# A change to a kernel

A Trainium2 kernel in Tile. Each change is traced through the code before it is run; then its result is given, and at the end why.

## The inputs

From the reference program:

~~~python
D_MODEL = 1024
BATCH = 1
SEQ = 256
DEPTH = 2
RWKV_HEADS = 8
RWKV_HEAD_DIM = 64
RWKV_WIDTH = RWKV_HEADS * RWKV_HEAD_DIM
DECAY_LORA = 64
ICLR_LORA = 64
GATE_LORA = 128
RWKV_GN_EPS = 64e-5
RWKV_COLS = 3 * RWKV_WIDTH + DECAY_LORA + ICLR_LORA + GATE_LORA
RWKV_SPLITS = (RWKV_WIDTH, 2 * RWKV_WIDTH, 3 * RWKV_WIDTH, 3 * RWKV_WIDTH + DECAY_LORA, 3 * RWKV_WIDTH + DECAY_LORA + ICLR_LORA)
NSA_Q_HEADS = 8
NSA_KV_HEADS = 2
NSA_GROUP = NSA_Q_HEADS // NSA_KV_HEADS
NSA_HEAD_DIM = 64
NSA_WIDTH = NSA_Q_HEADS * NSA_HEAD_DIM
CMP_STRIDE = 16
CMP_BLOCK = 2 * CMP_STRIDE
CMP_HIDDEN = 256
SEL_BLOCK = 64
SEL_TOPK = 16
WINDOW = 512
Q_BLOCK = 128
FORCE_SCORE = 1e4
NEG_INF = -1e30
ROPE_THETA = 500000.0
ROPE_DIM = NSA_HEAD_DIM // 4
KV_COLS = 6 * NSA_KV_HEADS * NSA_HEAD_DIM
NSA_GATE_COLS = 3 * NSA_Q_HEADS
MERGE_COLS = 2 * D_MODEL
IN_COLS = RWKV_COLS + NSA_WIDTH + KV_COLS + NSA_GATE_COLS + MERGE_COLS
N_EXPERTS = 16
N_GROUPS = 4
TOP_K = 2
D_EXPERT = 512
~~~

The reference program's inputs, by name, type and shape:

~~~text
x: float32 [1, 256, 1024]
c: float32 [1, 1024]
w_ada: float32 [2, 1024, 6144]
b_ada: float32 [2, 6144]
norm_g: float32 [2, 2, 1024]
w_in: float32 [2, 1024, 5144]
b_in: float32 [2, 5144]
rwkv_mu: float32 [2, 1792]
rwkv_w0: float32 [2, 512]
rwkv_w2: float32 [2, 64, 512]
rwkv_a0: float32 [2, 512]
rwkv_a2: float32 [2, 64, 512]
rwkv_g2: float32 [2, 128, 512]
rwkv_k_k: float32 [2, 512]
rwkv_k_a: float32 [2, 512]
rwkv_r_k: float32 [2, 8, 64]
rwkv_gn_g: float32 [2, 512]
rwkv_gn_b: float32 [2, 512]
qk_norm_g: float32 [2, 4, 64]
cmp_pos: float32 [2, 2, 32, 64]
cmp_w1: float32 [2, 2, 2048, 256]
cmp_w2: float32 [2, 2, 256, 64]
w_up_rwkv: float32 [2, 512, 1024]
w_up_nsa: float32 [2, 512, 1024]
w_out: float32 [2, 1024, 1024]
router_w: float32 [1024, 16]
router_b: float32 [16]
exp_w_gate: float32 [2, 16, 1024, 512]
exp_w_up: float32 [2, 16, 1024, 512]
exp_w_down: float32 [2, 16, 512, 1024]
~~~

## The kernel

This version passes the check below. Parts that the changes do not touch are left out, as marked.

~~~python
import itertools
import math
from contextlib import ExitStack, contextmanager
import numpy as np
import concourse.bass as bass
import concourse.tile as tile
from concourse import mybir
from concourse._compat import with_exitstack
F32 = mybir.dt.float32
F32R = mybir.dt.float32r
I32 = mybir.dt.int32
AF = mybir.ActivationFunctionType
ALU = mybir.AluOpType
AX = mybir.AxisListType
T = 256
D = 1024
L = 2
NK = D // 128
NE = 16
NPAIR = NE // 2
ORDER = (0, 1, 6, 7, 2, 3, 4, 5)
CAP = 64
LATER = 0
PW = (2,)
STEPS = "a p0 p1 a i0 a i1 k c0 a b p2 a i2 c1 h a p3 a i3 c2 a c3 a q z m4 r"
MS, MP, MQ = 0, 0, 0
XB = 4
RA_N, RB_N, RC_N = 3, 5, 7
NEG = -1e30
TINY = float(np.finfo(np.float32).tiny)
DEC = 0.5 * math.exp(-0.5)
GELU_C = math.sqrt(2.0 / math.pi)
MAGIC = float(0x5F3759DF)
V_ADA, V_NG, V_BIN, V_MU, V_W0, V_A0, V_KK, V_KA, V_RK, V_GNG, V_GNB, V_BM, V_C = (
    0, 48, 64, 78, 92, 96, 100, 104, 108, 112, 116, 120, 136)
NV = 144
C_ID, C_B64, C_TRI, C_SM, C_AM, C_CM, C_B8, C_LM = 0, 128, 256, 384, 640, 896, 1024, 1152
C_BM, C_DJ, C_IO, C_RM, C_LOW, C_COS, C_SIN, C_CC, C_CS, C_RI = (
    1536, 1552, 1560, 1816, 2072, 2088, 2104, 2120, 2128, 2136)
C_ST = 2138
NCST = 2170
R_B, R_G = 0, 1304
NR = 1304 + 256
M_WA, M_G2, M_C2, M_CP, M_WG = 0, 512, 1024, 1280, 1312
NM = 1312 + 192
def _rope(pos):
    inv = np.power(np.float32(500000.0), -np.arange(8, dtype=np.float32) * np.float32(2.0) / np.float32(16))
    ang = pos.astype(np.float32)[:, None] * inv[None, :].astype(np.float32)
    return np.cos(ang).astype(np.float32), np.sin(ang).astype(np.float32)
def _constants():
# ... lines 51 to 81 left out
    c[:32, C_CC:C_CC + 8] = np.tile(co, (2, 1))
    c[:32, C_CS:C_CS + 8] = np.tile(si, (2, 1))
# ... lines 84 to 88 left out
def tile_trunk(ctx: ExitStack, tc: tile.TileContext, a: dict, layers=L, dump=None):
# ... lines 90 to 92 left out
    cst = ctx.enter_context(tc.tile_pool(name="cst", bufs=1))
    ringa = ctx.enter_context(tc.tile_pool(name="ringa", bufs=RA_N, reuse_waits="tile"))
    ringd = ctx.enter_context(tc.tile_pool(name="ringd", bufs=1, reuse_waits="tile"))
    lay = ctx.enter_context(tc.tile_pool(name="lay", bufs=1))
    tn = ctx.enter_context(tc.tile_pool(name="tn", bufs=2))
    phase = {}
    def psum_phase(name, **bufs):
        if phase:
            phase["stack"].close()
        phase["stack"] = ExitStack()
        phase["pool"] = phase["stack"].enter_context(
            tc.tile_pool(name="ps" + name, bufs=2, space=bass.MemoryType.PSUM, reuse_waits="tile"))
        phase["bufs"] = bufs
    def ps(tag):
        return phase["pool"].tile([128, 512], F32, name="ps_" + tag, tag=tag, bufs=phase["bufs"][tag])
    C = cst.tile([128, NCST], F32, name="C")
    ac.dma_start(C[:, 0:128], a["cst"][:, 0:128])
    ident = C[:, C_ID:C_ID + 128]
    ones = cst.tile([128, 128], F32, name="ones")
    ve.memset(ones, 1.0)
    mhalf = cst.tile([128, 1], F32, name="mhalf")
    ve.memset(mhalf, -0.5)
    xT = cst.tile([128, NK, T], F32, name="xT")
    rw = cst.tile([128, NK * NE + NE], F32, name="rw")
    @contextmanager
    def later(n):
        tc.cur_priority += n
        yield
        tc.cur_priority -= n
    def load(name, *idx, pool=None):
        w = (pool or ringa).tile([128, 2048], F32, name="w", tag="w")
        src = a[name]
        for i in idx:
            src = src[i]
        sp.dma_start(w, src)
        return w
    def rsqrt_n(x, n, pool, parts=128):
        it = pool.tile([128, n], I32, name="rs_i", tag=f"rs_i{n}")[:parts]
        h = pool.tile([128, n], F32, name="rs_h", tag=f"rs_h{n}")[:parts]
        t = pool.tile([128, n], F32, name="rs_t", tag=f"rs_t{n}")[:parts]
# ... lines 133 to 136 left out
        for i in range(3):
            ve.tensor_mul(t, y, y)
            ve.tensor_mul(t, t, h)
            y2 = pool.tile([128, n], F32, name="rs_y", tag=f"rs_y{n}_{i % 2}")[:parts]
# ... lines 141 to 143 left out
    def rsqrt(x, n, pool, parts=128):
        if n not in PW:
            return rsqrt_n(x, n, pool, parts)
        y = pool.tile([128, n], F32, name="rs", tag=f"rs{n}")[:parts]
        po.tensor_tensor(y, x, mhalf[:parts].to_broadcast([parts, n]), op=ALU.pow)
        return y
    def bc(ap, shape):
        return ap.to_broadcast(shape)
    def load_vec(l):
        v = lay.tile([128, NV], F32, name="vec", tag="vec", bufs=2)
        ac.dma_start(v, a["vec"][l])
        return v
    def ada_begin(v):
        cs = lay.tile([128, NK], F32, name="cs", tag="cs")
        ac.activation(cs, v[:, V_C:V_C + 8], AF.Tanh, scale=0.5)
        ve.tensor_scalar(cs, cs, 0.5, 0.5, op0=ALU.mult, op1=ALU.add)
        ve.tensor_mul(cs, cs, v[:, V_C:V_C + 8])
        return cs
    def ada_piece(l, ci, mod, v, crow):
        for r in range(2):
            w = load("ada", l, ci, r, pool=ringd).rearrange("p (j k) -> p j k", j=2)
            for j in range(2):
                o = 4 * ci + 2 * r + j
                ve.tensor_tensor_reduce(w[:, j, :], w[:, j, :], crow, 1.0, 0.0, op0=ALU.mult, op1=ALU.add,
                                        accum_out=mod[:, o:o + 1])
        ve.tensor_add(mod[:, ci * 4:ci * 4 + 4], mod[:, ci * 4:ci * 4 + 4], v[:, V_ADA + ci * 4:V_ADA + ci * 4 + 4])
    def sumsq(p, d, sq):
        ac.activation(sq, xT[:, d, :], AF.Square)
        for tt in range(2):
            pe.matmul(p[:, tt * 128:tt * 128 + 128], lhsT=sq[:, tt * 128:tt * 128 + 128], rhs=ones,
                      start=(d == 0 and tt == 0), stop=(d == NK - 1), skip_group_check=True)
    def norm_rs(p):
        ms = tn.tile([128, 2], F32, name="ms", tag="ms")
        ve.tensor_scalar(ms, p[:, 0:256:128], 1.0 / D, 1e-6, op0=ALU.mult, op1=ALU.add)
        return rsqrt(ms, 2, tn)
    def norm_gain(v, which, mod, sc0):
        G = tn.tile([128, NK], F32, name="ng", tag="ng")
        ve.scalar_tensor_tensor(G, mod[:, sc0:sc0 + 8], 1.0, v[:, V_NG + 8 * which:V_NG + 8 * which + 8],
                                op0=ALU.add, op1=ALU.mult)
        return G
    def rs_rows(rs):
        rx = tn.tile([128, 2, 128], F32, name="rx", tag="rx", bufs=1)
        ve.tensor_copy(rx, bc(rs.unsqueeze(2), [128, 2, 128]))
        pr = ps("tr")
        for tt in range(2):
            pe.transpose(pr[:, tt * 128:tt * 128 + 128], rx[:, tt, :], ident)
        r = lay.tile([128, T], F32, name="rsb", tag="rsb")
        ac.activation(r, pr[:, 0:T], AF.Copy)
        return r
    def norm_apply(hT, pr, G, mod, sh0):
        for k in range(NK):
            h = hT[:, k, 0:T]
            ve.scalar_tensor_tensor(h, xT[:, k, :], G[:, k:k + 1], pr[:, 0:T], op0=ALU.mult, op1=ALU.mult)
            ac.activation(h, h, AF.Identity, bias=mod[:, sh0 + k:sh0 + k + 1])
    def split(hi, lo, x):
        ac.activation(hi, x, AF.Copy)
        ve.tensor_sub(lo, x, hi.bitcast(F32))
    def split_w(pool, w):
        wh, wl = [pool.tile([128, NK, 128], F32R, name=f"w2{i}", tag=f"w2{i}") for i in range(2)]
        split(wh, wl, w)
        return wh, wl
    def mm3(out, w2, x2, ks=range(NK)):
        for k in ks:
            for i, j in ((0, 0), (1, 0), (0, 1)):
                pe.matmul(out, lhsT=w2[i][:, k, :], rhs=x2[j][:, k, :], start=(k == ks[0] and not (i or j)),
                          stop=(k == ks[-1] and j == 1), skip_group_check=True)
    persist = {}
    psum_phase("A0", mm=2, tr=2, rw=2, sq=1, rc=1)
    v = load_vec(0)
    sp.dma_start(xT, a["x"])
    cs = ada_begin(v)
    pss = ps("sq")
    for k in range(NK):
        sq = tn.tile([128, T], F32, name="nt1", tag="nt1")
        sumsq(pss, k, sq)
    persist["pr"] = rs_rows(norm_rs(pss))
    mod = lay.tile([128, 48], F32, name="mod", tag="mod", bufs=2)
    with tc.tile_pool(name="start", bufs=8, reuse_waits="tile") as start:
        csx = start.tile([128, NK, 32], F32, name="csx", tag="csx", bufs=1)
        ve.tensor_copy(csx, bc(cs.unsqueeze(2), [128, NK, 32]))
        part = start.tile([128, 1], F32, name="part", tag="part", bufs=1)
        ve.memset(part, 1.0 / 32)
        for ci in range(4):
            p = ps("mm")
            for r in range(2):
                w = load("ada0", ci, r, pool=start)
                for j in range(4):
                    pe.matmul(p[32 * j:32 * j + 32, :], lhsT=csx[:, 4 * r + j], rhs=w[:, 512 * j:512 * j + 512],
                              start=(r == 0), stop=(r == 1), skip_group_check=True)
            rows_ = start.tile([128, 512], F32, name="adar", tag="adar", bufs=2)
            ac.activation(rows_, p, AF.Copy)
            p = ps("tr")
            for j in range(4):
                pe.matmul(p[:, j:j + 1], lhsT=rows_[:, 128 * j:128 * j + 128], rhs=part, start=True, stop=True)
            ve.tensor_add(mod[:, ci * 4:ci * 4 + 4], p[:, 0:4], v[:, V_ADA + ci * 4:V_ADA + ci * 4 + 4])
    persist["mod"], persist["vec"] = mod, v
    sp.dma_start(C[:, 128:], a["cst"][:, 128:])
    for l in range(layers):
        mod, v = persist["mod"], persist["vec"]
        todo = [(l, ci, mod, v) for ci in range(4, 12)]
        if l + 1 < layers:
            mod2, v2 = lay.tile([128, 48], F32, name="mod", tag="mod", bufs=2), load_vec(l + 1)
            persist["mod"], persist["vec"] = mod2, v2
            todo += [(l + 1, ci, mod2, v2) for ci in range(4)]
        hT = lay.tile([128, NK, T + 1], F32, name="hT", tag="hT")
        norm_apply(hT, persist["pr"], norm_gain(v, 0, mod, 8), mod, 0)
        dump(f"h{l}", hT[:, :, 0:T])
        P = ExitStack()
        wk = P.enter_context(tc.tile_pool(name=f"wk{l}", bufs=1, reuse_waits="tile"))
        row = wk.tile([128, NR], F32, name="row")
        mis = wk.tile([128, NM], F32, name="mis")
# ... lines 255 to 259 left out
        hv = wk.tile([128, 8], F32, name="hv")
        ve.tensor_scalar(hv, v[:, V_W0:V_W0 + 8], 0.5, None, op0=ALU.mult)
        hka = wk.tile([128, 8], F32, name="hka")
        ve.tensor_scalar(hka[:, 0:4], v[:, V_KA:V_KA + 4], 0.5, None, op0=ALU.mult)
        ve.tensor_scalar(hka[:, 4:8], v[:, V_KA:V_KA + 4], -0.5, 1.0, op0=ALU.mult, op1=ALU.add)
        omu = wk.tile([128, 28], F32, name="omu")
        ve.tensor_scalar(omu[:, 0:14], v[:, V_MU:V_MU + 14], -1.0, 1.0, op0=ALU.mult, op1=ALU.add)
        ve.tensor_mul(omu[:, 14:28], omu[:, 0:14], v[:, V_BIN:V_BIN + 14])
        hbm = wk.tile([128, 16], F32, name="hbm")
        ve.tensor_scalar(hbm, v[:, V_BM:V_BM + 16], 0.5, None, op0=ALU.mult)
        yaT = wk.tile([128, 4, T], F32, name="yaT")
        ybT = wk.tile([128, 4, T], F32, name="ybT")
        win = persist.pop("win", {})
        def wcol(ci, l=l, win=win):
            if ci not in win:
                win[ci] = load("win", l, ci).rearrange("p (k n) -> p k n", k=NK)
            return win[ci]
        NA = ExitStack()
        nka = NA.enter_context(tc.tile_pool(name=f"nka{l}", bufs=1, reuse_waits="tile", side="right"))
        RP = ExitStack()
        rk3 = RP.enter_context(tc.tile_pool(name=f"ri{l}", bufs=1, reuse_waits="tile", side="right"))
        rk2 = RP.enter_context(tc.tile_pool(name=f"rk{l}", bufs=1, reuse_waits="tile", side="right"))
        RQ = ExitStack()
        rk1 = RQ.enter_context(tc.tile_pool(name=f"rp{l}", bufs=1, reuse_waits="tile"))
        def rt(shape, name, bufs=1, dt=F32):
            return (rk3 if name in ("Xs", "TT", "Tm", "Al") else rk2).tile([128] + shape, dt, name=name, tag=name, bufs=bufs)
        def rp(shape, name, bufs=1, dt=F32):
            return rk1.tile([128] + shape, dt, name=name, tag=name, bufs=bufs)
        def proj(col, j, out):
            ci, o = col
            w = wcol(ci)
            p = ps("mm")
            for k in range(NK):
                pe.matmul(p[:, 0:T], lhsT=w[:, k, o:o + 128], rhs=hT[:, k, 0:T], start=(k == 0), stop=(k == NK - 1))
            pb = rp([T + 1], "pb", 2)
            po.memset(pb[:, 0:1], 0.0)
            ac.activation(pb[:, 1:T + 1], p[:, 0:T], AF.Identity, bias=v[:, V_BIN + j:V_BIN + j + 1])
            t = rp([T], "pbt")
            ac.activation(t, p[:, 0:T], AF.Identity, scale=omu[:, j:j + 1], bias=omu[:, 14 + j:15 + j])
            ve.scalar_tensor_tensor(out, pb[:, 0:T], v[:, V_MU + j:V_MU + j + 1], t, op0=ALU.mult, op1=ALU.add)
# ... lines 300 to 302 left out
        crow = lay.tile([128, D], F32, name="crow", tag="crow")
# ... lines 304 to 310 left out
        TL = rp([2, T], "TL")
# ... lines 312 to 330 left out
        def prep(p):
            cols = [((2 + 3 * p + i) // 2, 128 * ((2 + 3 * p + i) % 2)) for i in range(3)]
            xr, xk, xv = rp([T], "xr", XB), rp([T], "xk", XB), rp([T], "xv", XB)
            proj(cols[0], p, xr)
            proj(cols[1], 4 + p, xk)
            proj(cols[2], 8 + p, xv)
            pz = ps("tr")
            pe.matmul(pz, lhsT=w2a2[:, p * 128:p * 128 + 128], rhs=TL.rearrange("p a t -> p (a t)"), start=True, stop=True)
            thz = rp([T], "thz")
            ac.activation(thz, pz[:, 0:T], AF.Tanh, scale=0.5, bias=hv[:, p:p + 1])
            tha = rp([T], "tha")
            ac.activation(tha, pz[:, T:2 * T], AF.Tanh, scale=0.5, bias=hv[:, 4 + p:5 + p])
            pg = ps("tr")
            pe.matmul(pg[:, 0:T], lhsT=g2[:, p * 128:p * 128 + 128], rhs=sgl, start=True, stop=True)
            gT = rt([T], "gT", 2)
            ac.activation(gT, pg[:, 0:T], AF.Copy)
            ve.tensor_scalar(thz, thz, 1.0, -DEC, op0=ALU.add, op1=ALU.mult)
            cum = rp([T], "cum")
            ve.tensor_tensor_scan(cum, C[:, C_RM:C_RM + T], thz, 0.0, op0=ALU.mult, op1=ALU.add)
            GP = rt([4, 65], "GP", 2)
# ... lines 351 to 356 left out
            ac.activation(sq, xk, AF.Square, scale=v[:, V_KK + p:V_KK + p + 1])
            pss = ps("tr")
            for tt in range(2):
                pe.matmul(pss[:, 128 * tt:128 * tt + 128], lhsT=sq[:, tt * 128:tt * 128 + 128], rhs=C[:, C_B64:C_B64 + 128],
                          start=True, stop=True)
            s4 = rt([4], "s4", 2)
            ve.tensor_scalar(s4, pss[:, 0:256:64], 1e-24, None, op0=ALU.max)
            rn = rsqrt(s4, 4, tn)
            rx = rp([T], "sq").rearrange("p (a d) -> p a d", a=4)
            ve.tensor_copy(rx, bc(rn.unsqueeze(2), [128, 4, 64]))
            prn = ps("tr")
            for tt in range(2):
                pe.transpose(prn[:, tt * 128:tt * 128 + 128], rx[:, 2 * tt:2 * tt + 2, :].rearrange("p a d -> p (a d)"), ident)
# ... lines 370 to 376 left out
            BK = rp([4, 128], "BK", 1)
# ... lines 378 to 380 left out
            AR, AT, RB = ARs[p % 2], ATs[p % 2], RBs[p % 2]
# ... lines 382 to 388 left out
            ve.scalar_tensor_tensor(rkp, xr, v[:, V_RK + p:V_RK + p + 1], kp, op0=ALU.mult, op1=ALU.mult)
            pbn = ps("tr")
            pe.matmul(pbn[:, 0:T], lhsT=C[:, C_B64:C_B64 + 128], rhs=rkp, start=True, stop=True)
            bon = rt([T], "bon", 2)
            ve.tensor_mul(bon, xv, pbn[:, 0:T])
            po.tensor_scalar(bon, bon, v[:, V_GNB + p:V_GNB + p + 1], None, op0=ALU.add)
            SC = rt([4, 256], "SC", 2)
            sm = C[:, C_SM:C_SM + 256].unsqueeze(1).to_broadcast([128, 2, 256])
            for c in range(0, 4, 2):
                psc = ps("tr")
                for i in range(2):
                    pe.matmul(psc[:, i * 256:i * 256 + 256], lhsT=BK[:, c + i, :], rhs=AR[:, c + i, :], start=True, stop=True)
                ve.tensor_mul(SC[:, c:c + 2, :], psc.rearrange("p (c n) -> p c n", c=2), sm)
            po.tensor_copy(AT[0:64, :, 0:64], SC[0:64, :, 0:64])
            ac.activation(AT[64:128, :, 64:128], SC[0:64, :, 64:128], AF.Copy)
            pbk = ps("tr")
            for c in range(4):
                pe.transpose(pbk[:, c * 128:c * 128 + 128], BK[:, c, :], ident)
            bkt = rt([4, 128], "bkt", 2)
            ac.activation(bkt.rearrange("p c n -> p (c n)"), pbk, AF.Copy)
            UV = rt([4, 128], "UV", 2)
            po.memset(UV[0:64], 0.0)
            pv = ps("tr")
            for i in range(2):
                pe.transpose(pv[:, i * 128:i * 128 + 128], xv[:, i * 128:i * 128 + 128], ident)
# ... lines 414 to 416 left out
            ac.activation(UV5[64:128, :, 1, :], pv4[64:128], AF.Copy)
            return AR, AT, RB, SC, UV, bkt, GP, gT, bon
        def inverse(p, AR, AT, RB, SC, UV, bkt, GP, gT, bon):
            tmp = rt([4, 128], "Xs", 2)
# ... lines 421 to 429 left out
            AB = rt([8, 4, 8], "AB", 1)
            ac.activation(AB.rearrange("p s c t -> p (s c t)"), pab[:, 0:256], AF.Copy)
            X = rt([4, 8], "X", 2)
# ... lines 433 to 437 left out
            TT = rt([4, 128], "TT", 2)
# ... lines 439 to 445 left out
            for li in range(3):
# ... lines 447 to 452 left out
                ac.activation(Xs.rearrange("p c n -> p (c n)"), px, AF.Copy)
                p2 = ps("rw")
                for c in range(4):
                    pe.matmul(p2[:, c * 128:c * 128 + 128], lhsT=Xs[:, c, :], rhs=TT[:, c, :], start=True, stop=True)
                p24 = p2.rearrange("p (c n) -> p c n", c=4)
                if li < 2:
                    Tm, TTn = rt([4, 128], "Tm", 2), rt([4, 128], "TT", 2)
                    ve.tensor_sub(TTn, TT, p24)
                    TT = TTn
# ... lines 462 to 464 left out
                    ac.activation(Tm.rearrange("p c n -> p (c n)"), p1, AF.Copy)
                else:
                    for h in range(2):
                        s = slice(64 * h, 64 * h + 64)
                        ve.tensor_sub(TTd[s], TT[s, :, s], p24[s, :, s])
            return TTd
        def chain(p, TTd, AR, AT, RB, SC, UV, bkt, GP, gT, bon):
            S = None
            pRY, pUS = ps("sq"), ps("rc")
            pR, pY = pRY[:, 0:256], pRY[:, 256:512]
            for c in range(4):
# ... lines 476 to 487 left out
                if c < 3:
# ... lines 489 to 493 left out
                    if c:
                        ve.tensor_add(Sn, S, pS[:, 0:64])
                        ve.tensor_scalar(Sn, Sn, GP[:, c, 64:65], None, op0=ALU.mult)
                    else:
                        ve.tensor_scalar(Sn, pS[:, 0:64], GP[:, c, 64:65], None, op0=ALU.mult)
                for h in range(2):
# ... lines 500 to 505 left out
                if c < 3:
                    S = Sn
# ... lines 508 to 531 left out
        def ada_step():
            if todo:
                ada_piece(*todo.pop(0), crow)
        merged = iter(range(16))
        def merges(n, h2=None):
            for j in itertools.islice(merged, n):
                w = wcol(12 + j // 2)
                p = ps("sq" if h2 and j % 3 == 2 else "mm")
                o = 128 * (j % 2)
                if h2:
                    mm3(p[:, 0:T], split_w(wsp, w[:, :, o:o + 128]), h2)
                else:
                    for k in range(NK):
                        pe.matmul(p[:, 0:T], lhsT=w[:, k, o:o + 128], rhs=hT[:, k, 0:T], start=(k == 0), stop=(k == NK - 1))
                ac.activation(mth[:, j, :], p[:, 0:T], AF.Tanh, scale=0.5, bias=hbm[:, j:j + 1])
        def nt(shape, name, bufs=1, dt=F32, pool=None):
            return (pool or nka).tile([128] + shape, dt, name=name, tag=name, bufs=bufs)
        QK = nt([2, 12, 64], "QK")
        KC = nt([2, 256], "KC")
        VS = nt([2, 2, 128], "VS")
        GT = nt([2, 24], "GT")
        def tok(tt, w, n, p, po_):
            for k in range(NK):
                pe.matmul(p[:, po_:po_ + n], lhsT=hT[:, k, tt * 128:tt * 128 + 128], rhs=w[:, k, 0:n],
                          start=(k == 0), stop=(k == NK - 1), skip_group_check=True)
        def rows2(o, n):
            return row[:, o:o + n].unsqueeze(1).to_broadcast([128, 2, n])
        hh = nt([128], "hh")
        blks = []
        qT = nt([4, T], "qT")
        KCZ = nt([2, 32], "KCZ")
        VC = nt([4, 64], "VC")
# ... lines 564 to 583 left out
        def compressed():
            p = ps("mm")
            for tt in range(2):
                tok(tt, wcol(7), 256, p, 256 * tt)
            ve.tensor_add(KC, p.rearrange("p (a n) -> p a n", a=2), rows2(R_B, 256))
            p = ps("mm")
            for tt in range(2):
                tok(tt, wgt, 24, p, 24 * tt)
            ve.tensor_add(GT, p[:, 0:48].rearrange("p (a n) -> p a n", a=2), rows2(R_B + 1280, 24))
            ac.activation(GT, GT, AF.Tanh, scale=0.5)
            ve.tensor_scalar(GT, GT, 0.5, 0.5, op0=ALU.mult, op1=ALU.add)
        def blocks():
            for i in range(2):
                p = ps("tr")
                for tt in range(2):
                    pe.transpose(p[:, tt * 128:tt * 128 + 128], KC[:, tt, 128 * i:128 * i + 128], ident)
# ... lines 600 to 605 left out
                for g in range(2):
                    for q in range(2):
                        src = kv4[64 * g:64 * g + 64, :, :, q]
                        e = ve if q == 0 else po
                        e.tensor_copy(blk[64 * q:64 * q + 64, 0:8, g, 0:15], src[:, :, 0:15])
                        e.tensor_copy(blk[64 * q:64 * q + 64, 8:16, g, 0:15], src[:, :, 1:16])
                ve.tensor_add(blk[:, :, :, 0:15], blk[:, :, :, 0:15],
                              cpos[:, i, :].unsqueeze(2).unsqueeze(3).to_broadcast([128, 16, 2, 15]))
        def project():
            for br in range(2):
                p = ps("mm")
                for tt in range(2):
                    tok(tt, wcol(8 + br), 256, p, 256 * tt)
# ... lines 619 to 622 left out
            for i in range(2):
                p = ps("mm")
                for tt in range(2):
                    tok(tt, wcol(10 + i), 256, p, 256 * tt)
                ve.tensor_add(QK[:, :, 4 * i:4 * i + 4, :].rearrange("p a h d -> p a (h d)"),
                              p.rearrange("p (a n) -> p a n", a=2), rows2(R_B + 768 + 256 * i, 256))
        def hidden_rows():
            for i in range(2):
                blk = blks[i]
                wc = [load("cmp", l, i, r).rearrange("p (k n) -> p k n", k=8) for r in range(2)]
                ph = ps("mm")
                for k in range(4):
                    for j in range(4):
# ... lines 636 to 639 left out
                ac.activation(hq, ph[:, 0:256], AF.Copy)
                p = ps("tr")
                for k in range(2):
                    pe.matmul(p[:, 32 * k:32 * k + 32], lhsT=hq[:, k * 128:k * 128 + 128], rhs=C[:, C_ST:C_ST + 32],
# ... lines 644 to 646 left out
        def compress():
# ... lines 648 to 653 left out
            ve.tensor_scalar(hh, hh, 0.5, None, op0=ALU.mult)
            p = ps("tr")
            for i in range(2):
                for k in range(2):
# ... lines 658 to 667 left out
            po.memset(KCZ, 0.0)
            p = ps("tr")
            pe.transpose(p[0:64, 0:32], kcm[0:32, 0, :], ident[0:32, 0:32])
            ac.activation(KCZ[0:64, 0, :], p[0:64, 0:32], AF.Copy)
            ve.tensor_copy(KCZ[64:128, 1, :], p[0:64, 0:32])
        def rotate():
# ... lines 674 to 678 left out
            for hp in range(0, 4, 2):
                p = ps("tr")
                for i in range(2):
                    for tt in range(2):
# ... lines 683 to 686 left out
        for step in STEPS.split():
            n = int(step[1:]) if step[1:] else 0
            if step[0] == "a":
                ada_step()
            elif step[0] == "p":
# ... lines 692 to 696 left out
                if n == 3:
                    RQ.close()
                    mg = P.enter_context(tc.tile_pool(name=f"mg{l}", bufs=1, reuse_waits="tile"))
                    mth = mg.tile([128, 16, T], F32, name="mth")
# ... lines 701 to 720 left out
        HS = ExitStack()
        wsp = HS.enter_context(tc.tile_pool(name=f"wsp{l}", bufs=2, reuse_waits="tile"))
        hsp = HS.enter_context(tc.tile_pool(name=f"hsp{l}", bufs=1, reuse_waits="tile"))
        h2 = [hsp.tile([128, NK, T], F32R, name=f"h2{i}") for i in range(2)]
        for k in range(NK):
            split(h2[0][:, k, :], h2[1][:, k, :], hT[:, k, 0:T])
        NP = ExitStack()
        nkb = NP.enter_context(tc.tile_pool(name=f"nkb{l}", bufs=1, reuse_waits="tile", side="right"))
        def nt(shape, name, bufs=1, dt=F32):
            return nkb.tile([128] + shape, dt, name=name, tag=name, bufs=bufs)
        merges(MQ, h2)
        KZ = nt([2, 2, 2, T], "KZ")
        PcT = nt([2, T], "PcT")
        po.memset(KZ, 0.0)
        p = ps("tr")
        for br in range(2):
            for tt in range(2):
# ... lines 738 to 743 left out
        GT4 = GT.rearrange("p a (h b) -> p a h b", b=3)
        ppc = ps("tr")
        for qt in range(2):
            p = ps("tr")
            for h in range(8):
                pe.matmul(p[:, 32 * h:32 * h + 32], lhsT=qT[:, h // 2, qt * 128:qt * 128 + 128], rhs=KCZ[:, h % 2, :],
# ... lines 750 to 768 left out
        for g in range(2):
            E = []
            for qt in range(2):
                n = 128 * (qt + 1)
                S_ = nt([4, 2, n], f"S{qt}", 2)
                mx = nt([4, 2], "mx", 2)
                am = C[:, C_AM + 128:C_AM + 256] if qt == 0 else C[:, C_AM:C_AM + 256]
                for r in range(4):
                    h = 4 * g + r
                    p = ps("rw" if r % 2 else "tr")
                    p3 = p[:, 0:2 * n].rearrange("p (b k) -> p b k", b=2)
                    pe.matmul(p3, lhsT=qT[:, h // 2, qt * 128:qt * 128 + 128], rhs=KZ[:, g, h % 2, :, 0:n],
# ... lines 781 to 798 left out
            for hp in range(2):
# ... lines 800 to 802 left out
                for i in range(2):
                    r = 2 * hp + i
                    PT = nt([2, 384], "PT", 2)
                    for b in range(2):
                        p = ps("rw" if b else "tr")
                        pe.transpose(p[:, 0:128], E[0][:, r, b, 0:128], ident)
                        pe.transpose(p[:, 128:256], E[1][:, r, b, 0:128], ident)
                        pe.transpose(p[:, 256:384], E[1][:, r, b, 128:256], ident)
                        (ac.activation(PT[:, b, :], p[:, 0:384], AF.Copy) if b else
                         ve.tensor_copy(PT[:, b, :], p[:, 0:384]))
                    pts.append(PT)
# ... lines 814 to 832 left out
        E_ = ExitStack()
        ringb = E_.enter_context(tc.tile_pool(name=f"ringb{l}", bufs=RB_N, reuse_waits="tile", side="right"))
        bg = E_.enter_context(tc.tile_pool(name=f"bg{l}", bufs=1, reuse_waits="tile", side="right"))
        U = ExitStack()
        wsp = U.enter_context(tc.tile_pool(name=f"wsu{l}", bufs=2, reuse_waits="tile", side="right"))
        mm_ = U.enter_context(tc.tile_pool(name=f"mm{l}", bufs=1, reuse_waits="tile", side="right"))
        mx_ = P.enter_context(tc.tile_pool(name=f"mx{l}", bufs=1, reuse_waits="tile"))
        y2, m2 = [[p_.tile([128, NK, T], F32R, name=f"{n}2{i}") for i in range(2)] for n, p_ in (("y", mx_), ("m", mm_))]
        gmh = tn.tile([128, NK], F32, name="gmh", tag="gmh")
        ve.tensor_scalar(gmh, mod[:, 16:24], 0.5, None, op0=ALU.mult)
        wu = [load("up", l, i, pool=ringb).rearrange("p (k n) -> p k n", k=4) for i in range(4)]
        wo = [load("wout", l, q, pool=ringb).rearrange("p (k n) -> p k n", k=NK) for q in range(4)]
        chunks = [(2 * q + e, m, r) for q in ORDER for m in range(3) for r in range(2) for e in range(2)]
        loaded = {}
        slots = []
        def fetch(upto):
            while len(loaded) < min(upto, len(chunks)):
                i = len(loaded)
                c = chunks[i]
                loaded[c] = load("exp", l, *c, pool=slots[i % len(slots)])
        for k in range(4):
            split(y2[0][:, k, :], y2[1][:, k, :], yaT[:, k, :])
            split(y2[0][:, 4 + k, :], y2[1][:, 4 + k, :], ybT[:, k, :])
        for j in range(NK):
            p = ps("mm")
            w2 = [wsp.tile([128, NK, 128], F32R, name=f"w2{i}", tag=f"w2{i}") for i in range(2)]
            for i in range(2):
# ... lines 860 to 862 left out
            m1, m = [mx_.tile([128, T], F32, name=f"m{i}", tag=f"m{i}", bufs=2) for i in range(2)]
# ... lines 864 to 868 left out
        ringc = E_.enter_context(tc.tile_pool(name=f"ringc{l}", bufs=RC_N, reuse_waits="tile"))
        slots += [ringa] * RA_N + [ringd] + [ringc] * RC_N + [ringb] * RB_N
        nring = len(slots)
        fetch(nring)
        G2 = lay.tile([128, NK], F32, name="G2", tag="G2")
        ve.scalar_tensor_tensor(G2, mod[:, 32:40], 1.0, v[:, V_NG + 8:V_NG + 16], op0=ALU.add, op1=ALU.mult)
        rwg = tn.tile([128, NK, NE], F32, name="rwg", tag="rwg", bufs=1)
        ve.tensor_mul(rwg, rw[:, 0:NK * NE].rearrange("p (k e) -> p k e", e=NE), bc(G2.unsqueeze(2), [128, NK, NE]))
        ht = bg.tile([128, 2, D], F32, name="ht", tag="ht")
# ... lines 878 to 881 left out
        ss = tn.tile([128, 2, 4], F32, name="ss", tag="ss")
        for d in range(NK):
            w = wo[d // 2]
            p = ps("mm")
            mm3(p[:, 0:T], split_w(wsp, w[:, :, (d % 2) * 128:(d % 2) * 128 + 128]), m2)
            ve.scalar_tensor_tensor(xT[:, d, :], p[:, 0:T], gmh[:, d:d + 1], xT[:, d, :], op0=ALU.mult, op1=ALU.add)
            pe.matmul(pL[0:16, 0:T], lhsT=rwg[:, d, :], rhs=xT[:, d, :], start=(d == 0), stop=(d == NK - 1),
                      skip_group_check=True)
            if d % 2:
                p = ps("tr")
                for i in range(2):
                    for tt in range(2):
                        pe.transpose(p[:, tt * 256 + i * 128:tt * 256 + i * 128 + 128],
                                     xT[:, d - 1 + i, tt * 128:tt * 128 + 128], ident)
                for tt in range(2):
                    ac.activation(tn.tile([128, T], F32, name="nt1", tag="nt1"), p[:, tt * 256:tt * 256 + 256], AF.Square,
# ... lines 898 to 901 left out
        mo = E_.enter_context(tc.tile_pool(name=f"mo{l}", bufs=1, reuse_waits="tile"))
        def mt(shape, name, bufs=1, dt=F32):
            return mo.tile([128] + shape, dt, name=name, tag=name, bufs=bufs)
        gfh = mt([NK], "gfh")
        ve.tensor_scalar(gfh, mod[:, 40:48], 0.5, None, op0=ALU.mult)
        ms = tn.tile([128, 2], F32, name="ms", tag="ms")
# ... lines 908 to 913 left out
        ve.tensor_copy(lg[0:16, T:384], pL[0:16, T:T + 1].to_broadcast([16, 128]))
        pl = ps("tr")
        for i in range(3):
            pe.transpose(pl[:, 16 * i:16 * i + 16], lg[0:16, 128 * i:128 * i + 128], ident[0:16, 0:16])
# ... lines 918 to 932 left out
        ve.tensor_reduce(gs.rearrange("p a g -> p (a g)"), pr6, axis=AX.X, op=ALU.max)
        hsTs = [mt([4, 128], "hsT"), mt([4, 64], "hsTx0"), mt([4, 64], "hsTx1")]
        scr = hsTs[0].rearrange("p f s -> p (f s)")
        def ranks(x, m, name):
            xi, xj = x.unsqueeze(3).to_broadcast([128, m, 4, 4]), x.unsqueeze(2).to_broadcast([128, m, 4, 4])
            o = 32 * (m - 2)
            gt, eq = [scr[:, o + i * 16 * m:o + (i + 1) * 16 * m].rearrange("p (m i j) -> p m i j", m=m, i=4) for i in range(2)]
            ve.tensor_tensor(gt, xj, xi, op=ALU.is_gt)
            ve.tensor_tensor(eq, xj, xi, op=ALU.is_equal)
            low = C[:, C_LOW:C_LOW + 16].rearrange("p (i j) -> p i j", i=4).unsqueeze(1).to_broadcast([128, m, 4, 4])
            ve.tensor_mul(eq, eq, low)
            ve.tensor_add(gt, gt, eq)
            r = mt([m, 4], name + "rk")
            ve.tensor_reduce(r, gt, axis=AX.X, op=ALU.add)
            return r
        gr = ranks(gs, 2, "g")
        ve.tensor_scalar(gr, gr, 0.0, None, op0=ALU.is_equal)
# ... lines 950 to 961 left out
        htl = lay.tile([128, NK, T + 1], F32R, name="htl", tag="hT").rearrange("p k t -> p (k t)")[:, 0:2 * D].rearrange(
# ... lines 963 to 967 left out
        ve.scalar_tensor_tensor(htl[:, 1], ht[:, 1], rs[:, 1:2], hth[:, 1].bitcast(F32), op0=ALU.mult, op1=ALU.subtract)
        pC = ps("tr")
        tri = C[:, C_TRI:C_TRI + 128]
        pe.matmul(pC[:, 0:32], lhsT=tri, rhs=sel.rearrange("p a e -> p (a e)"), start=True, stop=False, skip_group_check=True)
# ... lines 972 to 982 left out
        ve.tensor_copy(cni[:, 16:24], cmx)
        cnt = [nc.values_load(cni[0:1, 16 + q:17 + q], min_val=0, max_val=T) for q in range(NPAIR)]
        psum_phase(f"M{l}", mm=4, tr=2, rw=2)
        OH, OW = mt([2, 256], "OH", dt=F32R), mt([2, 2, 64], "OW")
        ohTs, ohTx = [mt([T], f"ohT{i}", dt=F32R) for i in range(2)], mt([2, T], "ohTx", dt=F32R)
        sws = [mt([1], f"sw{i}") for i in range(3)]
        yh, yl = lay.tile([128, D], F32R, name="yh", tag="crow"), mt([D], "yl", dt=F32R)
        xeA = mt([NK, T], "xeA")
        xeB = bg.tile([128, 2, D], F32, name="xeB", tag="ht").rearrange("p a n -> p (a n)").rearrange("p (k t) -> p k t", k=NK)
        xes = [xeA, xeB]
        iota = C[:, C_IO:C_IO + 256]
        def gather(xe):
            for kq in range(4):
                p = ps("rw")
                for k in range(2):
                    kk_ = 2 * kq + k
                    for i, h in enumerate((hth, htl)):
                        for tt in range(2):
                            pe.matmul(p[:, k * 256:k * 256 + 256], lhsT=h[:, tt, kk_ * 128:kk_ * 128 + 128], rhs=OH[:, tt],
                                      start=(i == 0 and tt == 0), stop=(i == 1 and tt == 1), skip_group_check=True)
                for k in range(2):
                    kk_ = 2 * kq + k
                    ac.activation(xe[:, kk_, 0:T], p[:, k * 256:k * 256 + 256], AF.Identity, scale=G2[:, kk_:kk_ + 1],
                                  bias=mod[:, 24 + kk_:25 + kk_])
        def gather4(e0, xe):
            for tt in range(2):
                ve.tensor_tensor(OH[:, tt].rearrange("p (e s) -> p e s", e=4),
                                 iota[:, 0:64].unsqueeze(1).to_broadcast([128, 4, 64]),
                                 rkp[:, tt, e0:e0 + 4].unsqueeze(2).to_broadcast([128, 4, 64]), op=ALU.is_equal)
            gather(xe)
        def places(cols, sw, put):
            for tt in range(2):
                for i, (e, s0) in enumerate(cols):
                    ve.tensor_scalar(OW[:, tt, i], iota[:, s0:s0 + 64], rkp[:, tt, e:e + 1], wt[:, tt, e:e + 1],
                                     op0=ALU.is_equal, op1=ALU.mult)
            pw = ps("tr")
            for tt in range(2):
                pe.transpose(pw[:, tt * 128:tt * 128 + 128], OW[:, tt].rearrange("p e s -> p (e s)"), ident)
            if sw is not None:
                ve.tensor_reduce(sw, pw[:, 0:T], axis=AX.X, op=ALU.add)
            for out, sl in put:
                ve.tensor_scalar(out, pw[sl, 0:T], 0.0, None, op0=ALU.is_gt)
        def gated(p_g, p_u, sw, parts, hsT):
            h = hs[0:parts]
            ac.activation(h, p_g, AF.Tanh, scale=0.5)
            ve.scalar_tensor_tensor(h, h, 1.0, p_g, op0=ALU.add, op1=ALU.mult)
            ve.scalar_tensor_tensor(h, p_u, sw[0:parts], h, op0=ALU.mult, op1=ALU.mult)
            p = ps("tr")
            for f in range(4):
                pe.transpose(p[:, f * parts:f * parts + parts], h[:, f * 128:f * 128 + 128], ident[0:parts, 0:parts])
            ac.activation(hsT.rearrange("p f s -> p (f s)"), p[:, 0:4 * parts], AF.Copy)
        def split_y(p, o):
            split(yh[:, o:o + 512], yl[:, o:o + 512], p)
        def scatter(cols, pss=None):
            for dj in range(0, NK, 2):
                p = ps("rw")
                for i in range(2):
                    o, ohT = cols[dj + i]
                    for j, y in enumerate((yh, yl)):
                        pe.matmul(p[:, i * 256:i * 256 + 256], lhsT=y[:, o:o + 128], rhs=ohT, start=(j == 0), stop=(j == 1),
                                  skip_group_check=True)
                for i in range(2):
                    d = dj + i
                    ve.scalar_tensor_tensor(xT[:, d, :], p[:, i * 256:i * 256 + 256], gfh[:, d:d + 1], xT[:, d, :],
                                            op0=ALU.mult, op1=ALU.add)
                    if pss is not None:
                        sumsq(pss, d, tn.tile([128, T], F32, name="nt1", tag="nt1"))
        def hidden(i):
            e0, xe = 2 * ORDER[i], xes[(i // 2) % 2]
            pg, pu = ps("mm"), ps("mm")
            for m, p in ((0, pg), (1, pu)):
                for k in range(NK):
                    for e in range(2):
                        w = loaded[e0 + e, m, k // 4].rearrange("p (k n) -> p k n", k=4)
                        o = 128 * (i % 2) + 64 * e
                        pe.matmul(p[64 * e:64 * e + 64, :], lhsT=xe[:, k, o:o + 64], rhs=w[:, k % 4, :],
                                  start=(k == 0), stop=(k == NK - 1), skip_group_check=True)
            gated(pg, pu, sws[i % 2], 128, hsTs[0])
            return hsTs[0]
        def down(i, hsT):
            e0 = 2 * ORDER[i]
            p2 = [ps("mm"), ps("mm")]
            for f in range(4):
                for n in range(2):
                    for e in range(2):
                        w = loaded[e0 + e, 2, f // 2].rearrange("p (k n) -> p k n", k=2)
                        pe.matmul(p2[n][64 * e:64 * e + 64, :], lhsT=hsT[:, f, 64 * e:64 * e + 64],
                                  rhs=w[:, f % 2, n * 512:n * 512 + 512], start=(f == 0), stop=(f == 3), skip_group_check=True)
            for n in range(2):
                split_y(p2[n], 512 * n)
        lo, hi = slice(0, 64), slice(64, 128)
        def block_hidden(e, b, wl, xe, hsT):
            places(((e, 64 * b), (e, 64 * b)), sws[2], ())
            p = ps("mm")
            for k in range(NK):
                for m in range(2):
                    w = wl[m, k // 4].rearrange("p (k n) -> p k n", k=4)
                    pe.matmul(p[64 * m:64 * m + 64, :], lhsT=xe[:, k, 64 * b:64 * b + 64], rhs=w[:, k % 4, :],
                              start=(k == 0), stop=(k == NK - 1), skip_group_check=True)
            gated(p[0:64], p[64:128], sws[2], 64, hsT)
        def block_down(e, b, wl, hsT):
            po.memset(ohTx.bitcast(F32), 0.0)
            places(((e, 64 * b), (e, 64 * b)), None, ((ohTx[lo, 0], lo), (ohTx[hi, 1], hi)))
            p = ps("mm")
            for f in range(4):
                w = wl[2, f // 2].rearrange("p (k n) -> p k n", k=2)
                for m in range(2):
                    pe.matmul(p[64 * m:64 * m + 64, :], lhsT=hsT[:, f, :], rhs=w[:, f % 2, 512 * m:512 * m + 512],
                              start=(f == 0), stop=(f == 3), skip_group_check=True)
            split_y(p, 0)
            scatter([(128 * (d % 4), ohTx[:, d // 4]) for d in range(NK)])
        def extra(i, xe, part, again=False):
            with tc.If(cnt[ORDER[i]] > CAP):
                for j in range(2):
                    e = 2 * ORDER[i] + j
                    n = nc.values_load(cni[0:1, e:e + 1], min_val=0, max_val=T)
                    with tc.If(n > CAP):
                        wl = {(m, r): load("exp", l, e, m, r, pool=ringc) if again else loaded[e, m, r]
                              for m in range(3) for r in range(2)}
                        if part == 0 or again:
                            for tt in range(2):
                                ve.tensor_scalar(OH[:, tt], iota, rkp[:, tt, e:e + 1], None, op0=ALU.is_equal)
                            gather(xe)
                            with tc.If(n > 2 * CAP):
                                for b in (2, 3):
                                    block_hidden(e, b, wl, xe, hsTs[1 + j])
                                    block_down(e, b, wl, hsTs[1 + j])
                            block_hidden(e, 1, wl, xe, hsTs[1 + j])
                        if part == 1 or again:
                            block_down(e, 1, wl, hsTs[1 + j])
        def prepare(i):
            q = ORDER[i]
            places(((2 * q, 0), (2 * q + 1, 0)), sws[i % 2], ((ohTs[i % 2], slice(0, 128)),))
        gather4(2 * ORDER[0], xes[0])
        prepare(0)
        for i in range(NPAIR):
            last = i == NPAIR - 1
            other = xes[1 - (i // 2) % 2]
            hsT = hidden(i)
            fetch(12 * i + nring + 8 * (i == 0))
            if last and l + 1 < layers:
                persist["win"] = {ci: load("win", l + 1, ci).rearrange("p (k n) -> p k n", k=NK) for ci in range(RA_N)}
            if i:
                extra(i, other, 0)
                fetch(12 * i + 8 + nring)
                extra(i, other, 1)
            if last:
                extra(0, other, 0, again=True)
            down(i, hsT)
            fetch(12 * i + 12 + nring)
            if not last:
                if i % 2:
                    gather4(2 * ORDER[i + 1], other)
                prepare(i + 1)
            cols = [(128 * d, ohTs[i % 2]) for d in range(NK)]
            if last and l + 1 < layers:
                pss = ps("mm")
                scatter(cols, pss)
                persist["pr"] = rs_rows(norm_rs(pss))
            else:
                scatter(cols)
        E_.close()
        if l + 1 < layers:
            psum_phase(f"A{l + 1}", mm=2, tr=2, rw=2, sq=1, rc=1)
        dump(f"xo{l}", xT)
    sp.dma_start(a["out"], xT)
    phase["stack"].close()
def _layout(inp):
    f = {k: np.asarray(v) for k, v in inp.items()}
    r = {}
    r["x"] = f["x"][0].T.reshape(NK, 128, T).transpose(1, 0, 2)
    def col(v, n):
        return v.reshape(n, 128).T
    vec, rows, mis, win, cmpw, up, out = [], [], [], [], [], [], []
    for l in range(L):
        b = f["b_in"][l]
        bm = b[3096:].reshape(2, 8, 128).transpose(1, 0, 2).reshape(16, 128)
        vec.append(np.concatenate([
            col(f["b_ada"][l], 48), col(f["norm_g"][l].reshape(-1), 16), col(b[:1792], 14), col(f["rwkv_mu"][l], 14),
            col(f["rwkv_w0"][l], 4), col(f["rwkv_a0"][l], 4), col(f["rwkv_k_k"][l], 4), col(f["rwkv_k_a"][l], 4),
            col(f["rwkv_r_k"][l].reshape(-1), 4), col(f["rwkv_gn_g"][l], 4), col(f["rwkv_gn_b"][l], 4), bm.T,
            col(f["c"][0], 8)], axis=1))
        rows.append(np.concatenate([b[2304:3072], b[1792:2304], b[3072:3096], f["qk_norm_g"][l].reshape(-1)]))
        w = f["w_in"][l]
        r_, k_, v_ = w[:, 0:512], w[:, 512:1024], w[:, 1024:1536]
        cols = [w[:, 1536:1792]]
        for p in range(4):
            cols += [z[:, p * 128:p * 128 + 128] for z in (r_, k_, v_)]
        cols += [w[:, 2304:3072], w[:, 1792:2304], w[:, 3096:].reshape(D, 2, 8, 128).transpose(0, 2, 1, 3).reshape(D, 2048)]
        win.append(np.concatenate(cols, axis=1).reshape(NK, 128, 20, 256).transpose(2, 1, 0, 3).reshape(20, 128, 2048))
        mis.append(np.concatenate([
            np.concatenate([f["rwkv_w2"][l], f["rwkv_a2"][l]], axis=0), f["rwkv_g2"][l],
            f["cmp_w2"][l].reshape(2, 2, 128, 64).transpose(2, 0, 1, 3).reshape(128, 256),
            f["cmp_pos"][l].reshape(2, 16, 128).transpose(2, 0, 1).reshape(128, 32),
            w[:, 3072:3096].reshape(NK, 128, 24).transpose(1, 0, 2).reshape(128, 192)], axis=1))
        cmpw.append(f["cmp_w1"][l].reshape(2, 2, 8, 128, 256).transpose(0, 1, 3, 2, 4).reshape(2, 2, 128, 2048))
        up.append(np.stack([f[n][l].reshape(4, 128, 2, 512)[:, :, h].transpose(1, 0, 2).reshape(128, 2048)
                            for h in range(2) for n in ("w_up_rwkv", "w_up_nsa")]))
        out.append(f["w_out"][l].reshape(NK, 128, 4, 256).transpose(2, 1, 0, 3).reshape(4, 128, 2048))
    r["vec"], r["row"], r["mis"], r["win"] = (np.stack(z) for z in (vec, rows, mis, win))
    r["cmp"], r["up"], r["out"] = (np.stack(z) for z in (cmpw, up, out))
    r["ada0"] = f["w_ada"][0, :, 0:2048].reshape(2, 4, 128, 4, 512).transpose(3, 0, 2, 1, 4).reshape(4, 2, 128, 2048)
# ... lines 1185 to 1192 left out
    r["cst"] = _constants()
    return {"in_" + k: np.ascontiguousarray(v) for k, v in r.items()}
def kernel(**inputs):
    import concourse.bacc as bacc
# ... lines 1197 to 1199 left out
    a = {k[3:]: nc.dram_tensor(k, v.shape, mybir.dt.from_np(v.dtype), kind="ExternalInput").ap() for k, v in arrays.items()}
    w_out = a.pop("out")
    a["wout"] = w_out
    a["out"] = nc.dram_tensor("y", (128, NK, T), F32, kind="ExternalOutput").ap()
# ... lines 1204 to 1206 left out
    y = np.asarray(r.results[0]["y"])
    return np.ascontiguousarray(y.transpose(2, 1, 0).reshape(1, T, D))
~~~

## The check

Each version is built for the chip and then run in the instruction-level simulator with its race detector on. The run must end, and the outputs must be finite and agree with the reference within bounds. A version can fail by a data race, a semaphore race, a deadlock, NaN or inf, wrong values, a read of memory that it has not written, or a refusal by the build. The simulator fills memory that was never written with NaN and refuses most reads of bytes that still belong to an earlier tile. Tile gives a tile its slot at its first write; tiles of one tag take their slots in the order in which the code first writes them, while other ready work may be reordered; a deadlock over slots is found when the kernel is built.

## Change 1, to the kernel above

~~~diff
--- before.py
+++ after.py
@@ -1057,19 +1057,16 @@
                         o = 128 * (i % 2) + 64 * e
                         pe.matmul(p[64 * e:64 * e + 64, :], lhsT=xe[:, k, o:o + 64], rhs=w[:, k % 4, :],
                                   start=(k == 0), stop=(k == NK - 1), skip_group_check=True)
-            gated(pg, pu, sws[i % 2], 128, hsTs[0])
-            return hsTs[0]
+            return pg, pu
         def down(i, hsT):
             e0 = 2 * ORDER[i]
             p2 = [ps("mm"), ps("mm")]
-            for f in range(4):
-                for n in range(2):
+            for f, n in ((0, 0), (0, 1), (1, 0), (1, 1), (2, 0), (3, 0), (2, 1), (3, 1)):
                     for e in range(2):
                         w = loaded[e0 + e, 2, f // 2].rearrange("p (k n) -> p k n", k=2)
                         pe.matmul(p2[n][64 * e:64 * e + 64, :], lhsT=hsT[:, f, 64 * e:64 * e + 64],
                                   rhs=w[:, f % 2, n * 512:n * 512 + 512], start=(f == 0), stop=(f == 3), skip_group_check=True)
-            for n in range(2):
-                split_y(p2[n], 512 * n)
+            return p2
         lo, hi = slice(0, 64), slice(64, 128)
         def block_hidden(e, b, wl, xe, hsT):
             places(((e, 64 * b), (e, 64 * b)), sws[2], ())
@@ -1113,34 +1110,47 @@
         def prepare(i):
             q = ORDER[i]
             places(((2 * q, 0), (2 * q + 1, 0)), sws[i % 2], ((ohTs[i % 2], slice(0, 128)),))
+        def places_of(i):
+            return [(128 * d, ohTs[i % 2]) for d in range(NK)]
+        def split_down(p2):
+            for n in range(2):
+                split_y(p2[n], 512 * n)
         gather4(2 * ORDER[0], xes[0])
         prepare(0)
-        for i in range(NPAIR):
-            last = i == NPAIR - 1
+        for i in range(NPAIR - 1):
             other = xes[1 - (i // 2) % 2]
-            hsT = hidden(i)
+            acc = hidden(i)
             fetch(12 * i + nring + 8 * (i == 0))
-            if last and l + 1 < layers:
-                persist["win"] = {ci: load("win", l + 1, ci).rearrange("p (k n) -> p k n", k=NK) for ci in range(RA_N)}
+            gated(*acc, sws[i % 2], 128, hsTs[0])
+            if i:
+                scatter(places_of(i - 1))
+            p2 = down(i, hsTs[0])
             if i:
                 extra(i, other, 0)
                 fetch(12 * i + 8 + nring)
                 extra(i, other, 1)
-            if last:
-                extra(0, other, 0, again=True)
-            down(i, hsT)
             fetch(12 * i + 12 + nring)
-            if not last:
-                if i % 2:
-                    gather4(2 * ORDER[i + 1], other)
-                prepare(i + 1)
-            cols = [(128 * d, ohTs[i % 2]) for d in range(NK)]
-            if last and l + 1 < layers:
-                pss = ps("mm")
-                scatter(cols, pss)
-                persist["pr"] = rs_rows(norm_rs(pss))
-            else:
-                scatter(cols)
+            split_down(p2)
+            if i % 2:
+                gather4(2 * ORDER[i + 1], other)
+            prepare(i + 1)
+        i = NPAIR - 1
+        acc = hidden(i)
+        scatter(places_of(i - 1))
+        if l + 1 < layers:
+            persist["win"] = {ci: load("win", l + 1, ci).rearrange("p (k n) -> p k n", k=NK) for ci in range(RA_N)}
+        other = xes[1 - (i // 2) % 2]
+        extra(i, other, 0)
+        extra(i, other, 1)
+        extra(0, other, 0, again=True)
+        gated(*acc, sws[i % 2], 128, hsTs[0])
+        split_down(down(i, hsTs[0]))
+        if l + 1 < layers:
+            pss = ps("mm")
+            scatter(places_of(i), pss)
+            persist["pr"] = rs_rows(norm_rs(pss))
+        else:
+            scatter(places_of(i))
         E_.close()
         if l + 1 < layers:
             psum_phase(f"A{l + 1}", mm=2, tr=2, rw=2, sq=1, rc=1)
~~~

### Trace

1. Hunks, in order.
- `hidden` drops its `gated` call and returns `pg, pu` (tag `mm`) still unevacuated.
- `down` walks eight listed `(f, n)` pairs and returns `p2` (two `mm` tiles) without `split_y`.
- `places_of(i)` names `ohTs[i % 2]`. `split_down` writes `yh`, `yl`.
- The loop covers i = 0..6. The scatter of pair i-1 moves after `gated` of pair i. `down` moves before the extras, and `split_down` after them.
- The tail for i = 7 runs `hidden`, `scatter(6)`, the `win` loads, three extras, `gated`, `down`, `split_down` and the last scatter. Two `fetch` calls and the final one are gone there.

2. `down` pair list. For n = 0 the f order is 0, 1, 2, 3. For n = 1 it is 0, 1, 2, 3. Each n has its own tile, hence its own bank, and e selects partitions 0-63 or 64-127, which are different quadrants. `start=(f == 0)` comes first in each bank and quadrant set. The Trainium skill's PSUM page says that `first_mm` clears the bank only in the written quadrants, so e = 1 does not clear e = 0's bits. The extra indentation of `for e` is legal Python. All sixteen matmuls remain.

3. `yh`/`yl` live longer now. Does anything overwrite pair i-1's rows before its scatter?
- i = 0: no scatter; `down(0)`, then `split_down` writes `yh`.
- i = 1: `scatter(places_of(0))` reads `yh`, then `extra(1, ...)` may reach `block_down`, whose `split_y(p, 0)` overwrites columns 0-511 and scatters them at once. Then `split_down(p2)` writes pair 1.
- i = 7: `scatter(places_of(6))` precedes all three extras, and `split_down(down(7, ...))` follows them.
In every trip the reader comes before the next writer in code order, and Tile records that dependency.

4. `ohTs` and `sws`, two of each in use by parity. At the end of trip i, `prepare(i + 1)` writes index (i+1) % 2. Its last reader, `scatter(places_of(i - 1))`, stands earlier in trip i. `ohTs[i % 2]` survives until trip i+1's scatter, and the next writer of that parity is `prepare(i + 2)`, after it. For the tail, `prepare(6)` gives `ohTs[0]` to `scatter(6)` and `prepare(7)` gives `ohTs[1]` to the last scatter. The `gated` of i reads `sws[i % 2]`, which `prepare(i)` wrote; the extras use `sws[2]` and `ohTx` only.

5. `mm` slots: `psum_phase(f"M{l}", mm=4, tr=2, rw=2)` fills all eight banks. Trip i: `pg`, `pu` hold two; `gated` evacuates them; `p2` holds two across the extras. `block_hidden` and `block_down` each take one `mm` tile at a time, read by `gated` or `split_y` before the next is needed. Demand is at most three or four. In the tail, `pg` and `pu` are held through the extras while `p2` of trip 6 was read by `split_down`, so two slots stay free for the extras. Could a rotating choice of slot hand the extras a held bank? With several blocks per expert, strict rotation would demand the held bank, whose release lies after the `tc.If`, and that would be a deadlock. The allocator instead takes slots from a free pool and gives them at the first write, so an evacuated bank can serve the next block. This closes by count, though it is the new pressure point.

6. `tr` and `rw`: `gated`, `places`, `rs_rows` use `tr` one tile at a time, each with a reader immediately after. `scatter` and `gather` use `rw` likewise. The last `pss = ps("mm")` comes after `down(7)`; `pg`, `pu` are evacuated by `gated` and `p2` by `split_down`, so it gets a slot.

7. Weight chunks. `slots` has 3 + 1 + 7 + 5 = 16 entries, so `nring` = 16, and there are 8 × 12 = 96 chunks.
- i = 0: `fetch(24)` replaces chunks 0-7, read by `hidden(0)`; after `down(0)`, `fetch(28)` replaces 8-11. Pair 0's extras reload with `again=True`.
- i = 1: `fetch(28)` adds nothing; `extra(1, other, 0)` reads chunks 12-19, then `fetch(36)` replaces them; `down(1)` and part 1 read 20-23 before `fetch(40)`.
- i = 6: `fetch(100)` is capped at 96, so every chunk is loaded. The tail therefore loses nothing by having no `fetch`.

8. Part 0 of an extra runs blocks 2 and 3 through `block_down`, reading m = 2 chunks as well; those are still held at that point, because `fetch(12 * i + 12 + nring)` follows part 1.

9. Tail loads. `win` goes into the three `ringa` slots, which last held chunks 80, 81 and 82: pair 6's down weights, read by `down(6)` and `extra(6, other, 1)`, both earlier. Reloads for `again` use `ringc`, which holds chunks 84-90. Their readers are `hidden(7)` and `extra(7, ...)`, already issued. `down(7)` needs chunks 92-95, positions 12-15, all `ringb`. So running `down(7)` after the reloads does not lose its weights.

10. Gathered tokens. In trip 1 `other` is `xes[1]`: the extra may overwrite it, then `gather4(2 * ORDER[2], other)` refills it for pairs 2 and 3. In trip 2 `other` is `xes[0]`, last used by `hidden(1)`. In the tail `other` is `xes[0]`, while `hidden(7)` read `xes[1]`. Columns for both pairs of a group of four stay intact.

11. `hs` and `hsTs[0]`. In the loop, `gated(i)` and `down(i)` complete their use of `hs`/`hsTs[0]` in code order before the extras write `hs[0:64]` and `hsTs[1 + j]`. In the tail the extras write `hs` first and `gated(7)` rewrites all 128 rows. The definition of `hs` is left out; no printed line ties its bytes to `yh` or `yl`, which are tiles of their own.

12. Sum of squares for the next layer. `sumsq` runs in the last scatter after each `xT[:, d, :]` update. `scatter(6)` and all extras already stand before it, so `pss` sees the final values, as `persist["pr"]` needs. Without a following layer the plain scatter runs and the output DMA follows it.

13. Weighing. No operand gains a new kind of access, and no SBUF tile is added. Every delayed value keeps its buffer until its reader. The riskiest new access is holding `pg, pu` (tail) or `p2` (loop) across the conditional extras, closed by `mm=4` with single-tile use inside the blocks. The forecast is that the version passes, with a slot deadlock as the remaining possibility.

Verdict before the run: it passes the check (chance of passing: 83 in 100).

### Result

The version deadlocked.

~~~text
DeadlockException: Deadlock detected!
Tile w_4626 (needed by I-4627, InstDMACopy from kernel.py::127) is waiting for a slot of tag 'w' (without tag= or offset=, a tile's tag is its name) of pool 'ringb0' (bufs=5); all of that tag's slots are held by w_3340, w_3342, w_3344, w_3346, w_3997.
Tile w_4634 (needed by I-4635, InstDMACopy from kernel.py::127) is waiting for a slot of tag 'w' (without tag= or offset=, a tile's tag is its name) of pool 'ringa' (bufs=3); all of that tag's slots are held by w_3948, w_3950, w_3952.
Tile w_4640 (needed by I-4641, InstDMACopy from kernel.py::127) is waiting for a slot of tag 'w' (without tag= or offset=, a tile's tag is its name) of pool 'ringd' (bufs=1); all of that tag's slots are held by w_3954.
Tile w_4771 (needed by I-4772, InstDMACopy from kernel.py::127) is waiting for a slot of tag 'w' (without tag= or offset=, a tile's tag is its name) of pool 'ringc0' (bufs=7); all of that tag's slots are held by w_3956, w_3958, w_3960, w_3962, w_3991, w_3993, w_3995.
Tile crow_10367 (needed by I-10368, InstDMACopy from kernel.py::304) is waiting for a slot of tag 'crow' (without tag= or offset=, a tile's tag is its name) of pool 'lay' (bufs=1); all of that tag's slots are held by yh_3855.
Tile ps_mm_4172 (needed by I-4101, BassTileConditionalBlock from kernel.py::1092) is waiting for a slot of tag 'mm' of pool 'psM0' (bufs=4); only 1 of that tag's slots is held (by ps_mm_4083), but this control-flow block can't start until as many are free as its body uses.
If the tiles on a line above must be live at the same time, raise bufs= for their tag or give some of them another tag.
  line 1214, in kernel: with tile.TileContext(nc) as tc:
~~~

## Trying a fix

The line for `ps_mm_4172` is the root: the block of I-4101 cannot start until as many `mm` slots of `psM0` are free as its body uses. Part 0 of `extra` calls `ps("mm")` five times per expert, ten in all, so it wants all four; `ps_mm_4083` holds one. Sixteen numbers lie between that tile's successor and I-4101, the matmuls of `down(1)`, so 4083 is `p2[0]`. Its `split_y` writes `yh[:, 0:512]`, which `block_down` writes earlier in code order, so it waits for the block. `p2[1]` goes to columns 512 on and can leave early. The ring lines and `crow_10367` are followers. The moved `p2 = down(...)` set it off; the tail repeats it with `pg`, `pu`. Both must be evacuated before extras or written after; splitting `p2` early would lose `yh`.

~~~diff
--- before.py
+++ after.py
@@ -1125,9 +1125,9 @@
             if i:
                 scatter(places_of(i - 1))
-            p2 = down(i, hsTs[0])
             if i:
                 extra(i, other, 0)
                 fetch(12 * i + 8 + nring)
                 extra(i, other, 1)
+            p2 = down(i, hsTs[0])
             fetch(12 * i + 12 + nring)
             split_down(p2)
@@ -1141,8 +1141,8 @@
             persist["win"] = {ci: load("win", l + 1, ci).rearrange("p (k n) -> p k n", k=NK) for ci in range(RA_N)}
         other = xes[1 - (i // 2) % 2]
+        gated(*acc, sws[i % 2], 128, hsTs[0])
         extra(i, other, 0)
         extra(i, other, 1)
         extra(0, other, 0, again=True)
-        gated(*acc, sws[i % 2], 128, hsTs[0])
         split_down(down(i, hsTs[0]))
         if l + 1 < layers:
~~~

Before every extra, `gated` has read `pg` and `pu`, and `p2` is first written after it, so all four `mm` slots can become free. `hsTs[0]` waits in SBUF while the extras use `hsTs[1 + j]`. The down chunks stay held until the last `fetch`; in the tail they lie in `ringb`, clear of the `ringc` reloads. The deferred scatter still reads `yh` before the extras. The remaining risk is the left-out definition of `hs`, likely a separate tile, or a second slot wait. Chance of passing: 90 in 100.

The patched version passed the check.

The run confirms that the build's slot wait is gone and no second fault shows; the patched version was not run on a chip. The patch cures the fault. It gives up starting `down` before the extras, and in the tail the late `gated`; the scatter stays deferred. "Both must be evacuated before extras or written after" is too strong: a block body that demands fewer `mm` slots would do too. The tail hunk was not tested alone.

## Why change 1 failed

The deciding rule comes from the message: a control-flow block starts as a unit, once as many slots of a tag are free as its body uses, even if the body's tiles live one at a time. If the block needs the slot of a carried tile, and the tile's reader waits for that block, neither can go first. Before the change `gated` inside `hidden` emptied `pg, pu` ahead of the extras, and `down` came after them.

On a chip. The build stops while the instructions are being ordered, so no program exists and nothing reaches a chip.

The trace in hindsight. Step 5 went wrong. It met the right tag and asked about held slots, then closed with "This closes by count" and "Demand is at most three or four". It assumed that inside `tc.If` slots are given one first write at a time from the free pool, and never checked what the block needs to start as a unit. Step 3 had listed the order of the writers of `yh` and used it only to rule out overwriting, not to ask what `split_down(p2)` waits for.

Step 13 repeats the closure, though it keeps a slot deadlock as the remaining possibility. Its tail case, `pg, pu` held over three extras, has the same fault in the code; no run showed it alone, and the patched version moves that `gated` as well. The chunk counts in steps 7 and 9 recount correctly, and the held `w` tiles fit them.

To carry over. When a change carries a PSUM tile across a `tc.If`, count every tile of that tag that the block's body makes, not only those live together, up to the tag's `bufs`, against the slots free before the block. Then check whether the carried tile's reader must itself wait for the block.
